# Regrouping the transpose rounds of the selected and window attention stage by KV head, with the gate-coefficient blocks packed into the free places of those rounds

A Trainium2 kernel in raw Bass, reviewed for correctness before it was run.

## The reference

~~~python
import math
import jax
import jax.numpy as jnp
from jax import lax
import numpy as np
D_MODEL = 1024
BATCH = 1
SEQ = 1024
DEPTH = 1
D_SSM = D_MODEL // 2
SSM_GROUP = 16
N_SSM_GROUPS = D_SSM // SSM_GROUP
SSM_STATE = 64
HEAD_DIM = 64
D_ATTN = D_MODEL - D_SSM
N_HEADS = D_ATTN // HEAD_DIM
N_KV_HEADS = 2
GQA = N_HEADS // N_KV_HEADS
D_KV = N_KV_HEADS * HEAD_DIM
D_IN = D_SSM + D_ATTN + 6 * D_KV + 3 * N_HEADS
CMP_BLOCK = 32
CMP_STRIDE = 16
SEL_BLOCK = 64
SEL_TOPK = 16
N_LOCAL_BLOCKS = 2
WINDOW = 512
Q_BLOCK = 128
N_BUCKETS = 32
MAX_DISTANCE = 128
N_GROUPS = 4
EXPERTS_PER_GROUP = 8
TOPK_EXPERT = 2
D_EXPERT = D_MODEL // 4
EPS = 1e-6
NEG = -1e30
BIG = 1e9
kernel_name = 'hymba_s5_nsa_hier_moe_block'
def _rmsnorm(x, g):
    x32 = x.astype(jnp.float32)
    y = x32 * lax.rsqrt(jnp.mean(x32 * x32, axis=-1, keepdims=True) + EPS)
    return (y * g.astype(jnp.float32)).astype(x.dtype)
def _t5_bucket(dist):
    n = jnp.maximum(dist, 0)
    max_exact = N_BUCKETS // 2
    nf = jnp.maximum(n, 1).astype(jnp.float32)
    large = max_exact + (jnp.log(nf / max_exact) / math.log(MAX_DISTANCE / max_exact)
                         * (N_BUCKETS - max_exact)).astype(jnp.int32)
    large = jnp.minimum(large, N_BUCKETS - 1)
    return jnp.where(n < max_exact, n, large)
def _masked_softmax(s, valid):
    p = jax.nn.softmax(jnp.where(valid, s, NEG), axis=-1)
    return jnp.where(valid, p, 0.0)
def _s5_mixer(u, a_re, a_im, b_re, b_im, c_re, c_im, d, log_dt, w_glu):
    bsz, seq, _ = u.shape
    f32 = jnp.float32
    u32 = u.astype(f32).reshape(bsz, seq, N_SSM_GROUPS, SSM_GROUP)
    lam = lax.complex(a_re.astype(f32), a_im.astype(f32))
    dt = jnp.exp(log_dt.astype(f32))[:, None]
    lam_bar = jnp.exp(lam * dt)
    b = lax.complex(b_re.astype(f32), b_im.astype(f32))
    b_bar = ((lam_bar - 1.0) / lam)[..., None] * b
    c = lax.complex(c_re.astype(f32), c_im.astype(f32))
    bu = jnp.einsum('blgh,gph->blgp', u32, b_bar)
    a = jnp.broadcast_to(lam_bar, bu.shape)
    def combine(left, right):
        a1, b1 = left
        a2, b2 = right
        return a1 * a2, a2 * b1 + b2
    _, states = lax.associative_scan(combine, (a, bu), axis=1)
    y = jnp.real(jnp.einsum('blgp,ghp->blgh', states, c)) + d.astype(f32) * u32
    y = jax.nn.gelu(y.reshape(bsz, seq, D_SSM)).astype(u.dtype)
    ya, yb = jnp.split(y @ w_glu, 2, axis=-1)
    return ya * jax.nn.sigmoid(yb)
def _nsa_mixer(q, k_cmp, v_cmp, k_sel, v_sel, k_win, v_win, gates,
               cmp_pos, cmp_w1, cmp_w2, rel_bias):
    f32 = jnp.float32
    bsz, seq = q.shape[:2]
    dtype = q.dtype
    scale = HEAD_DIM ** -0.5
    q = q.reshape(bsz, seq, N_KV_HEADS, GQA, HEAD_DIM)
    kvs = [a.reshape(bsz, seq, N_KV_HEADS, HEAD_DIM) for a in (k_cmp, v_cmp, k_sel, v_sel, k_win, v_win)]
    k_cmp, v_cmp, k_sel, v_sel, k_win, v_win = kvs
    bias_tab = rel_bias.astype(f32).reshape(N_BUCKETS, N_KV_HEADS, GQA)
    t = jnp.arange(seq)
    n_cmp = (seq - CMP_BLOCK) // CMP_STRIDE + 1
    cidx = np.arange(n_cmp)[:, None] * CMP_STRIDE + np.arange(CMP_BLOCK)[None, :]
    def compress(kv, i):
        blocks = kv[:, cidx] + cmp_pos[i][None, None, :, None, :]
        hid = jax.nn.gelu(jnp.einsum('bnlhd,lde->bnhe', blocks, cmp_w1[i]))
        return jnp.einsum('bnhe,ef->bnhf', hid, cmp_w2[i])
    kc = compress(k_cmp, 0)
    vc = compress(v_cmp, 1)
    cmp_end = jnp.asarray(cidx[:, -1])
    dist_c = t[:, None] - cmp_end[None, :]
    valid_c = dist_c >= 0
    bias_c = bias_tab[_t5_bucket(dist_c)].transpose(2, 3, 0, 1)
    s_c = jnp.einsum('bthgd,bnhd->bhgtn', q, kc).astype(f32) * scale + bias_c
    p_c = _masked_softmax(s_c, valid_c)
    o_cmp = jnp.einsum('bhgtn,bnhd->bthgd', p_c.astype(dtype), vc)
    n_sel = seq // SEL_BLOCK
    cs = np.arange(n_cmp)[:, None] * CMP_STRIDE
    ss = np.arange(n_sel)[None, :] * SEL_BLOCK
    overlap = np.clip(np.minimum(cs + CMP_BLOCK, ss + SEL_BLOCK) - np.maximum(cs, ss), 0, None) / CMP_BLOCK
    overlap = jnp.asarray(overlap, dtype=f32)
    imp = jnp.einsum('bhgtn,nj->bhtj', p_c, overlap)
    j = jnp.arange(n_sel)[None, :]
    blk_t = (t // SEL_BLOCK)[:, None]
    forced = (j == 0) | ((j <= blk_t) & (j > blk_t - N_LOCAL_BLOCKS))
    future = j > blk_t
    imp = jnp.where(forced, BIG, jnp.where(future, -BIG, imp))
    n_top = min(SEL_TOPK, n_sel)
    _, sel_idx = lax.top_k(imp, n_top)
    k_blk = k_sel.reshape(bsz, n_sel, SEL_BLOCK, N_KV_HEADS, HEAD_DIM).transpose(0, 3, 1, 2, 4)
    v_blk = v_sel.reshape(bsz, n_sel, SEL_BLOCK, N_KV_HEADS, HEAD_DIM).transpose(0, 3, 1, 2, 4)
    pad = ((0, 0), (WINDOW, 0), (0, 0), (0, 0))
    k_win_p = jnp.pad(k_win, pad)
    v_win_p = jnp.pad(v_win, pad)
    bi = jnp.arange(bsz)[:, None, None, None]
    hi = jnp.arange(N_KV_HEADS)[None, :, None, None]
    inner = jnp.arange(SEL_BLOCK)
    win_off = jnp.arange(Q_BLOCK + WINDOW) - WINDOW
    n_sk = n_top * SEL_BLOCK
    def query_block(c):
        t0 = c * Q_BLOCK
        tq = t0 + jnp.arange(Q_BLOCK)
        qc = lax.dynamic_slice_in_dim(q, t0, Q_BLOCK, axis=1)
        ic = lax.dynamic_slice_in_dim(sel_idx, t0, Q_BLOCK, axis=2)
        ks = k_blk[bi, hi, ic].reshape(bsz, N_KV_HEADS, Q_BLOCK, n_sk, HEAD_DIM)
        vs = v_blk[bi, hi, ic].reshape(bsz, N_KV_HEADS, Q_BLOCK, n_sk, HEAD_DIM)
        pos_s = (ic[..., None] * SEL_BLOCK + inner).reshape(bsz, N_KV_HEADS, Q_BLOCK, n_sk)
        dist_s = tq[None, None, :, None] - pos_s
        bias_s = jnp.moveaxis(bias_tab[_t5_bucket(dist_s), hi], -1, 2)
        s_s = jnp.einsum('bqhgd,bhqsd->bhgqs', qc, ks).astype(f32) * scale + bias_s
        p_s = _masked_softmax(s_s, (dist_s >= 0)[:, :, None])
        o_s = jnp.einsum('bhgqs,bhqsd->bqhgd', p_s.astype(dtype), vs)
        kw = lax.dynamic_slice_in_dim(k_win_p, t0, Q_BLOCK + WINDOW, axis=1)
        vw = lax.dynamic_slice_in_dim(v_win_p, t0, Q_BLOCK + WINDOW, axis=1)
        pos_w = t0 + win_off
        dist_w = tq[:, None] - pos_w[None, :]
        valid_w = (dist_w >= 0) & (dist_w < WINDOW) & (pos_w[None, :] >= 0)
        bias_w = bias_tab[_t5_bucket(dist_w)].transpose(2, 3, 0, 1)
        s_w = jnp.einsum('bqhgd,bkhd->bhgqk', qc, kw).astype(f32) * scale + bias_w
        p_w = _masked_softmax(s_w, valid_w)
        o_w = jnp.einsum('bhgqk,bkhd->bqhgd', p_w.astype(dtype), vw)
        return o_s, o_w
    o_sel, o_win = lax.map(query_block, jnp.arange(seq // Q_BLOCK))
    def unblock(o):
        return jnp.moveaxis(o, 0, 1).reshape(bsz, seq, N_KV_HEADS, GQA, HEAD_DIM)
    g = jax.nn.sigmoid(gates.astype(f32)).reshape(bsz, seq, N_KV_HEADS, GQA, 3).astype(dtype)
    o = g[..., 0:1] * o_cmp + g[..., 1:2] * unblock(o_sel) + g[..., 2:3] * unblock(o_win)
    return o.reshape(bsz, seq, D_ATTN)
def _hier_moe(h, rg_w, rg_b, re_w, re_b, w_gate, w_up, w_down):
    f32 = jnp.float32
    bsz, seq, d = h.shape
    ht = h.reshape(-1, d)
    pg = jax.nn.softmax((ht @ rg_w + rg_b).astype(f32), axis=-1)
    g_val, g_idx = lax.top_k(pg, 1)
    le = (jnp.einsum('td,ode->toe', ht, re_w) + re_b).astype(f32)
    le = jnp.take_along_axis(le, g_idx[:, :, None], axis=1)[:, 0]
    pe = jax.nn.softmax(le, axis=-1)
    e_val, e_idx = lax.top_k(pe, TOPK_EXPERT)
    e_val = e_val / jnp.sum(e_val, axis=-1, keepdims=True)
    w = g_val * e_val
    coef = jnp.sum(jax.nn.one_hot(e_idx, EXPERTS_PER_GROUP, dtype=f32) * w[..., None], axis=1)
    out = jnp.zeros_like(ht)
    for o in range(N_GROUPS):
        c_o = jnp.where(g_idx == o, coef, 0.0).astype(h.dtype)
        hid = jax.nn.silu(jnp.einsum('td,edf->tef', ht, w_gate[o])) * jnp.einsum('td,edf->tef', ht, w_up[o])
        out = out + jnp.einsum('tef,efd->td', hid * c_o[:, :, None], w_down[o])
    return out.reshape(bsz, seq, d)
def setup_inputs(seed: int = 0) -> dict:
    key = jax.random.key(seed)
    ks = jax.random.split(key, 28)
    def nrm(k, shape, scale):
        return scale * jax.random.normal(k, shape, dtype=jnp.float32)
    L = DEPTH
    G, P, H = N_SSM_GROUPS, SSM_STATE, SSM_GROUP
    return {
        'x': nrm(ks[0], (BATCH, SEQ, D_MODEL), 1.0),
        'norm1_g': 1.0 + nrm(ks[1], (L, D_MODEL), 0.02),
        'norm2_g': 1.0 + nrm(ks[2], (L, D_MODEL), 0.02),
        'final_g': 1.0 + nrm(ks[3], (D_MODEL,), 0.02),
        'w_in': nrm(ks[4], (L, D_MODEL, D_IN), D_MODEL ** -0.5),
        'w_out': nrm(ks[5], (L, D_SSM + D_ATTN, D_MODEL), (D_SSM + D_ATTN) ** -0.5),
        'ssm_a_re': -0.5 + nrm(ks[6], (L, G, P), 0.01),
        'ssm_a_im': math.pi * jnp.arange(P, dtype=jnp.float32)[None, None, :] + nrm(ks[7], (L, G, P), 0.01),
        'ssm_b_re': nrm(ks[8], (L, G, P, H), (0.5 / H) ** 0.5),
        'ssm_b_im': nrm(ks[9], (L, G, P, H), (0.5 / H) ** 0.5),
        'ssm_c_re': nrm(ks[10], (L, G, H, P), (0.5 / P) ** 0.5),
        'ssm_c_im': nrm(ks[11], (L, G, H, P), (0.5 / P) ** 0.5),
        'ssm_d': nrm(ks[12], (L, G, H), 1.0),
        'ssm_log_dt': jax.random.uniform(ks[13], (L, G), dtype=jnp.float32,
                                         minval=math.log(1e-3), maxval=math.log(1e-1)),
        'ssm_w_glu': nrm(ks[14], (L, D_SSM, 2 * D_SSM), D_SSM ** -0.5),
        'cmp_pos': nrm(ks[15], (L, 2, CMP_BLOCK, HEAD_DIM), 0.02),
        'cmp_w1': nrm(ks[16], (L, 2, CMP_BLOCK, HEAD_DIM, HEAD_DIM), (CMP_BLOCK * HEAD_DIM) ** -0.5),
        'cmp_w2': nrm(ks[17], (L, 2, HEAD_DIM, HEAD_DIM), HEAD_DIM ** -0.5),
        'rel_bias': nrm(ks[18], (N_BUCKETS, N_HEADS), 0.5),
        'router_g_w': nrm(ks[19], (L, D_MODEL, N_GROUPS), D_MODEL ** -0.5),
        'router_g_b': nrm(ks[20], (L, N_GROUPS), 0.01),
        'router_e_w': nrm(ks[21], (L, N_GROUPS, D_MODEL, EXPERTS_PER_GROUP), D_MODEL ** -0.5),
        'router_e_b': nrm(ks[22], (L, N_GROUPS, EXPERTS_PER_GROUP), 0.01),
        'exp_w_gate': nrm(ks[23], (L, N_GROUPS, EXPERTS_PER_GROUP, D_MODEL, D_EXPERT), D_MODEL ** -0.5),
        'exp_w_up': nrm(ks[24], (L, N_GROUPS, EXPERTS_PER_GROUP, D_MODEL, D_EXPERT), D_MODEL ** -0.5),
        'exp_w_down': nrm(ks[25], (L, N_GROUPS, EXPERTS_PER_GROUP, D_EXPERT, D_MODEL), D_EXPERT ** -0.5),
    }
def reference(x, norm1_g, norm2_g, final_g, w_in, w_out, ssm_a_re, ssm_a_im, ssm_b_re, ssm_b_im,
              ssm_c_re, ssm_c_im, ssm_d, ssm_log_dt, ssm_w_glu, cmp_pos, cmp_w1, cmp_w2, rel_bias,
              router_g_w, router_g_b, router_e_w, router_e_b, exp_w_gate, exp_w_up, exp_w_down):
    o_q = D_SSM
    o_kv = D_SSM + D_ATTN
    o_g = o_kv + 6 * D_KV
    for l in range(DEPTH):
        h = _rmsnorm(x, norm1_g[l])
        z = h @ w_in[l]
        u_ssm = z[..., :o_q]
        q = z[..., o_q:o_kv]
        k_cmp, v_cmp, k_sel, v_sel, k_win, v_win = jnp.split(z[..., o_kv:o_g], 6, axis=-1)
        gates = z[..., o_g:]
        y_ssm = _s5_mixer(u_ssm, ssm_a_re[l], ssm_a_im[l], ssm_b_re[l], ssm_b_im[l],
                          ssm_c_re[l], ssm_c_im[l], ssm_d[l], ssm_log_dt[l], ssm_w_glu[l])
        y_attn = _nsa_mixer(q, k_cmp, v_cmp, k_sel, v_sel, k_win, v_win, gates,
                            cmp_pos[l], cmp_w1[l], cmp_w2[l], rel_bias)
        x = x + jnp.concatenate([y_ssm, y_attn], axis=-1) @ w_out[l]
        h = _rmsnorm(x, norm2_g[l])
        x = x + _hier_moe(h, router_g_w[l], router_g_b[l], router_e_w[l], router_e_b[l],
                          exp_w_gate[l], exp_w_up[l], exp_w_down[l])
    return _rmsnorm(x, final_g)
_drawn_inputs = setup_inputs
def setup_inputs(seed=0):
    import zlib
    import numpy as np
    out = dict(_drawn_inputs(seed))
    spreads = {}
    factors = {'norm1_g': 2.764,
     'final_g': 9.041,
     'ssm_a_re': 64.0,
     'cmp_pos': 10.549,
     'router_g_b': 20.438,
     'router_e_b': 14.583,
     'norm2_g': 3.429,
     'ssm_a_im': 3.291,
     'ssm_b_re': 4.794,
     'ssm_b_im': 4.429,
     'ssm_c_re': 4.357,
     'ssm_c_im': 4.263,
     'ssm_log_dt': 3.47}
    for name, (base, spread) in spreads.items():
        noise = np.random.default_rng([zlib.crc32(name.encode()), seed]).standard_normal(out[name].shape)
        drawn = base * np.exp(spread * noise) if base else spread * noise
        out[name] = jnp.asarray(drawn.astype(out[name].dtype))
    for name, factor in factors.items():
        out[name] = (out[name] * factor).astype(out[name].dtype)
    return out
~~~

## The kernel before

This version passed the check below.

Parts that the change does not touch are left out, as marked.

~~~python
import itertools
import math
from contextlib import ExitStack
import numpy as np
import concourse.bass as bass
from concourse import mybir
F32 = mybir.dt.float32
I32 = mybir.dt.int32
ALU = mybir.AluOpType
ACT = mybir.ActivationFunctionType
AX = mybir.AxisListType
P = 128
T = 1024
D = 1024
NT = T // P
KD = D // P
EPS = 1e-6
MASKED = -1e30
GROUPS, GH, STATE, STEPS = 32, 16, 64, 8
GL = GROUPS // 2
CHUNKS = T // STEPS
HEADS, KV, HD = 8, 2, 64
GQA = HEADS // KV
CMP_BLOCK, CMP_STRIDE, WINDOW = 32, 16, 512
NCMP = (T - CMP_BLOCK) // CMP_STRIDE + 1
BUCKETS, MAX_DIST = 32, 128
NEAR = 2 * P
BIAS_W = WINDOW + P
O_KV, O_GATE, D_IN = 1024, 1792, 1816
NG, EPG, E, DE = 4, 8, 32, 256
UN, WBUFS = 4, 6
ORDER = "FFFFPPFFPPPSPSSPSSSPSSSS"
FIXED = (0, 1, 2, 16, 17, 18)
RANKED, FULL = E // 2 - 3, 5
EXPERT = [2 * EPG * (n % (2 * EPG) // EPG) + EPG * (n // (2 * EPG)) + n % EPG for n in range(E)]
COLS = len(FIXED) + 2 * FULL + RANKED - FULL
SLOT_TILES_EXTRA = 21
OVER_IDS = 24
LISTS_AT = 2
DIRECT = 2
DUMMY = T
NEAR_W = NEAR + P
NC = NCMP + 1
CMP_TM = NC + 8 * (NT - 1)
CMP_Y = CMP_TM + 7
BIAS_COLS = NEAR_W + CMP_STRIDE * CMP_Y
# ... lines 47 to 108 left out
def stage_project(nc, d, m, psum, sem, sb):
# ... lines 110 to 165 left out
    with nc.Block() as block:
# ... lines 167 to 273 left out
        def _(pe):
# ... lines 275 to 316 left out
            def job(k):
# ... lines 318 to 321 left out
                elif k == 2:
                    pe.wait_ge(w_loaded[0], 16 * w_dmas[0])
                if load and jobs[k - 1][1] != load:
                    pe.wait_ge(w_loaded[load % 2], 16 * w_dmas[load])
                if k >= 4:
# ... lines 327 to 363 left out
        def _(dve):
            chain = Chain(dve, chain_s, m.get("chained", 0))
            V = nc.vector
            def transposed(i):
# ... lines 368 to 417 left out
def inverse_root(nc, chain, out, root, ss, t):
    V = nc.vector
# ... lines 420 to 427 left out
def s5_parameters(nc, dve, chain, m, s5, bri, cri, tmp, psum, s5_in, raw_t, exp_in, exp_out, rows_done, rows_stored):
    V = nc.vector
# ... lines 430 to 577 left out
def stage_s5(nc, d, m, psum, sem, sb):
    V = nc.vector
# ... lines 580 to 628 left out
    with nc.Block() as block:
# ... lines 630 to 680 left out
        def _(pe):
# ... lines 682 to 721 left out
            def outputs(n):
                pe.wait_ge(turned, n + 1)
                for k in range(4):
                    gl = 4 * n + k
                    for ri in range(2):
                        for gh in range(2):
                            half = slice(gh * 64, gh * 64 + 64)
                            ins = nc.tensor.matmul(y_bank(2 * n + gh)[:, k * P:k * P + P], ring(s, gl)[half, ri],
                                                   m["m2"][half, ri, gl, GH:], start=False, stop=k == 3 and ri == 1)
                            if k == 3 and ri == 1:
                                ins.then_inc(y_done, 1)
            def late_q(n, c0, c1):
                if n == 0 and c0 == 0:
                    pe.wait_ge(m["q_again"], 16 * 8)
                if n >= 2 and c0 == 0:
                    pe.wait_ge(q_out, n - 1)
                for c in range(c0, c1):
# ... lines 739 to 831 left out
def stage_compress(nc, d, m, psum, sem, sb):
    V = nc.vector
    rows_d = m["bias_rows"]
    pt = m["x1"][:, 0:2, 0:512].rearrange("p c (h q) -> p c h q", h=GQA)
    ctm = sb("ctm", [P, HEADS, CMP_TM])
    w1, flipped = m["w1"], m["flipped"]
    win = m["wout"][:].rearrange("p a b -> p (a b)")[:, 0:4096].rearrange("p (i l v n) -> p i l v n", i=2, v=KV, n=NC)
    w2 = sb("w2", [HD, 2, HD])
    posraw = sb("posraw", [2 * CMP_BLOCK, 2, HD])
# ... lines 841 to 843 left out
    vc = sb("vc", [P, P])
    sc = m["x1"][:, 2:5, 0:512].rearrange("p c (h v n) -> p c h v n", h=GQA, v=KV)
    stat = sb("cmp_stat", [P, 3, 4, GQA, KV])
    pos_in, zeroed = sem("cmp_pos_in"), m["zeroed"]
    ctm_in = sem("ctm_in")
# ... lines 849 to 852 left out
    qk_done, s_taken, s_ready, e_done = sem("c_qk_done"), sem("c_s_taken"), sem("c_s_ready"), sem("c_e_done")
    t_done, t_out, pv_done, o_out = sem("c_t_done"), sem("c_t_out"), sem("c_pv_done"), sem("c_o_out")
    scaled = sem("c_scaled")
    flip_done, flip_out = sem("flip_done"), sem("flip_out")
# ... lines 857 to 860 left out
    with nc.Block() as block:
        @block.sync
        def _(sp):
            for v in range(KV):
                sp.dma_start(posraw[:, v], d["cmp_pos"][0].rearrange("i l e -> (i l) e")).then_inc(pos_in, 16)
            for i in range(2):
# ... lines 867 to 883 left out
        def _(act):
# ... lines 885 to 905 left out
            act.wait_ge(zeroed, 2)
            for v in range(KV):
                half = slice(v * HD, v * HD + HD)
                nc.scalar.copy(kc[half, v * NC:v * NC + NC], psum[3][0:HD, v * NC:v * NC + NC]).then_inc(kv_out, 1)
# ... lines 910 to 913 left out
            def taken(c):
                act.wait_ge(pv_done, c + 1)
                nc.scalar.copy(m["oat"][:, :, c * P:c * P + P], psum[0].rearrange("p (h q) -> p h q", h=GQA)
                               ).then_inc(o_out, 1)
            gate(2)
            exps(0)
            for c in range(NT):
# ... lines 921 to 923 left out
                if c >= 2:
                    act.wait_ge(pv_done, c - 1)
                nc.scalar.copy(pt[:, c % 2], psum[3].rearrange("p (h q) -> p h q", h=GQA)).then_inc(t_out, 1)
                for n, part in after_tile[c]:
                    if part:
# ... lines 929 to 934 left out
        def _(pe):
# ... lines 936 to 954 left out
            def scores(c):
                if c >= 2:
                    pe.wait_ge(s_taken, c - 1)
                for h in range(GQA):
                    ins = nc.tensor.matmul(psum[1 + c % 2][:, h * P:h * P + P], m["qt"][:, h, c * P:c * P + P], kc[:],
                                           start=True, stop=True)
                ins.then_inc(qk_done, 1)
            def outputs(c):
# ... lines 963 to 965 left out
                nc.tensor.matmul(psum[0], vc[:], pt[:, c % 2].rearrange("p h q -> p (h q)"), start=True, stop=True
                                 ).then_inc(pv_done, 1)
            pe.wait_ge(m["wglu_in"], 16)
            for part in (1, 0):
                glu(0, part)
            pe.wait_ge(pos_in, 16 * (KV + 2))
            nc.tensor.transpose(psum[0][:, 0:2 * CMP_BLOCK], posraw[:].rearrange("p v e -> p (v e)"),
                                m["ident"][0:2 * CMP_BLOCK, 0:2 * CMP_BLOCK]).then_inc(pos_t, 1)
# ... lines 974 to 991 left out
            for c in range(NT):
# ... lines 993 to 997 left out
                if c >= 1:
                    pe.wait_ge(t_out, c)
                for h in range(GQA):
                    ins = nc.tensor.transpose(psum[3][:, h * P:h * P + P],
                                              sc[:, c % 3, h].rearrange("p v n -> p (v n)"), m["ident"])
# ... lines 1003 to 1009 left out
        def _(dve):
            chain = Chain(dve, chain_s, m.get("chained", 0))
            for i, name in enumerate(("kct", "vct")):
                for odd in range(2):
                    half = slice(odd * HD, odd * HD + HD)
                    for v in range(KV):
                        src = m[name][v * HD:v * HD + HD, odd:odd + 1]
                        src = bass.AP(tensor=src.tensor, offset=src.offset,
                                      ap=[list(src.ap[0]), [2, CMP_BLOCK // 2], [CMP_STRIDE, NCMP]])
                        chain.note(V.tensor_copy(win[half, i, :, v, 0:NCMP], src))
                dve.wait_ge(pos_t, 1)
                for odd in range(2):
                    half = slice(odd * HD, odd * HD + HD)
                    chain.note(V.tensor_copy(win[half, i, :, :, NCMP],
                                             bc(psum[0][half, i * CMP_BLOCK + odd:(i + 1) * CMP_BLOCK:2], KV, 2)))
                chain.sync()
                dve.sem_inc(win_ready, 1)
            dve.wait_ge(ctm_in, 16 * NT)
            def scored(c):
# ... lines 1029 to 1032 left out
                m0 = 8 * (NT - 1 - c)
                V.tensor_tensor(s, psum[1 + c % 2].rearrange("p (h v n) -> p h v n", h=GQA, v=KV),
                                ctm[:, :, m0:m0 + NC].rearrange("p (v h) n -> p h v n", v=KV), ALU.add).then_inc(s_taken, 1)
                dve.wait_ge(s_taken, c + 1)
                if c >= 3:
                    dve.wait_ge(s_ready, c - 2)
                V.tensor_reduce(stat[:, c % 3, 0], s, axis=AX.X, op=ALU.max).then_inc(max_done, 1)
            def factors(c):
# ... lines 1041 to 1043 left out
                chain(V.reciprocal(inverse, total))
                gate = m["gates"][:, c].rearrange("p (v h b) -> p h v b", v=KV, h=GQA)[:, :, :, 0]
                chain(V.tensor_tensor(factor, inverse, gate, ALU.mult))
                if c == 0:
                    chain(V.tensor_scalar(factor, factor, m["seen"], None, ALU.mult))
                V.tensor_tensor(sc[:, c % 3], sc[:, c % 3], bc(factor, NC, 3), ALU.mult).then_inc(scaled, 1)
            def gated(n):
                dve.wait_ge(th_done, n + 1)
                dve.wait_ge(glu_done, 2 * n + 2)
                V.scalar_tensor_tensor(m["ys"][:, n // 2, (n % 2) * 512:(n % 2) * 512 + 512], th[:, n % 2], 1.0, psum[4 + n % 2],
                                       ALU.add, ALU.mult).then_inc(glu_out, 1)
            gated(0)
            gated(1)
            scored(0)
            for c in range(NT):
                if c + 1 < NT:
                    scored(c + 1)
                factors(c)
                for n in {0: (2,), 1: (3,), 2: (4,), 4: (5,), 6: (6,), 7: (7,)}.get(c, ()):
                    gated(n)
            m["chained"] = chain.n
def stage_attend(nc, d, m, psum, sem, sb):
    V = nc.vector
    prob = m["prob"]
    pt = [m["pt0"], m["pt1"]]
    low = sb("low", [P, 2, KV, 2])
    mix_coef = sb("mix_coef", [P, 2, HEADS])
    wide = sb("mix_wide", [P, 2, 512])
    sums = m["sums"]
    qk_done, low_done, e_done = sem("qk_done"), sem("low_done"), sem("e_done")
    t_done, t_out, pv_done = sem("t_done2"), [sem("t_out_act"), sem("t_out_dve")], sem("pv_done")
    coef_done, wide_done = sem("coef_done"), sem("wide_done")
    o_out, o_ready = m["o_out"], m["o_ready"]
    chain_s = m["chain_s"]
    def blocks(c, br):
        return list(range(0 if br == 0 else max(0, c - WINDOW // P), c + 1))
    units = []
    for c in range(NT):
        for brs in ([(0, 1)] if c < 4 else [(0,), (1,)]):
            units += [(c, i, brs) for i in range(GQA)]
    parts = [[(v, j) for v in range(KV) for j in range(len(brs))] for _, _, brs in units]
    passes = [0]
    for ps in parts:
        passes.append(passes[-1] + len(ps))
    def cols(u, v, j):
        return v * T + j * 512
    def pieces(u):
        c, _, brs = units[u]
        return [(v, j, br, n, kb) for v in range(KV) for j, br in enumerate(brs) for n, kb in enumerate(blocks(c, br))]
    rounds, rounds_of, of_unit, mixed_by = [], [], [], {}
    for u, (c, i, brs) in enumerate(units):
        items = [("p", u, n, piece) for n, piece in enumerate(pieces(u))]
        last = len(items)
        for k in [u - 1] * (u > 0) + [u] * (u == len(units) - 1):
            c0, i0, brs0 = units[k]
            if i0 == GQA - 1:
                for br in brs0:
                    items += [("w", (c0, br), n, None) for n in range(4)]
                    mixed_by[c0, br] = (len(rounds) + (len(items) - 1) // 8, k)
        rounds_of.append(list(range(len(rounds), len(rounds) - (-len(items) // 8))))
        of_unit.append(rounds_of[-1][:-(-last // 8)])
        rounds += [items[n:n + 8] for n in range(0, len(items), 8)]
    mixes = list(mixed_by)
    BOTH, ON_ACT, ON_DVE = ((0,), (1,)), ((0, 1), ()), ((), (0, 1))
    halves_of = []
    for u, (c, _, _) in enumerate(units):
        halves_of += [BOTH if c < 2 else ON_DVE if n else ON_ACT for n in range(len(rounds_of[u]))]
    outs = [list(itertools.accumulate(1 if h[e] else 0 for h in halves_of)) for e in range(2)]
    def evicted(eng, r):
        for e in range(2):
            if halves_of[r][e]:
                eng.wait_ge(t_out[e], outs[e][r])
    mixed = [[(c, br) for br in brs] if i == GQA - 1 else [] for c, i, brs in units]
    with nc.Block() as block:
        @block.sync
        def _(sp):
            sp.dma_start(m["wout"][:, 0:4], d["w_out"][0, 0:512].rearrange("(k p) n -> p k n", p=P)).then_inc(m["wout_in"], 16)
            for v in range(KV):
                src = d["w_out"][0, 512 + v * 256:768 + v * 256].rearrange("(i e) n -> e i n", e=HD)
                sp.dma_start(m["wout"][v * HD:v * HD + HD, 4:8], src).then_inc(m["wout_in"], 16)
            sp.dma_start(m["x1"][:], d["x"][0].rearrange("(i p) n -> p i n", p=P)).then_inc(m["x_in"], 16)
            sp.dma_start(m["g2"], d["norm2_g"][0].rearrange("(p k) -> p k", k=KD)).then_inc(m["r_in"], 16)
            sp.dma_start(m["rw"][:, :, 0:NG], d["router_g_w"][0].rearrange("(p k) n -> p k n", k=KD)).then_inc(m["r_in"], 16)
            for g in range(NG):
                sp.dma_start(m["rw"][:, :, NG + g * EPG:NG + g * EPG + EPG],
                             d["router_e_w"][0, g].rearrange("(p k) n -> p k n", k=KD)).then_inc(m["r_in"], 16)
            sp.dma_start(m["rb"][:, 0:NG], bc(d["router_g_b"][0], P, 0)).then_inc(m["r_in"], 16)
            sp.dma_start(m["rb"][:, NG:], bc(d["router_e_b"][0].rearrange("g e -> (g e)"), P, 0)).then_inc(m["r_in"], 16)
        @block.gpsimd
        def _(gp):
            for n, (c, br) in enumerate(mixes):
                if c and not br:
                    add_branches(nc, gp, m, c - 1)
                gp.wait_ge(coef_done, n + 1)
                if c:
                    gp.wait_ge(t_done, mixed_by[c - 1, br][0] + 1)
                nc.gpsimd.tensor_copy(wide[:, br].rearrange("p (i v e) -> p i v e", i=GQA, v=KV),
                                      bc(mix_coef[:, br].rearrange("p (v i) -> p i v", v=KV), HD, 3)).then_inc(wide_done, 1)
        def half_bank(h, n):
            return psum[4 + h][:, n * HD:n * HD + HD]
        def of_half(blocks, h):
            return blocks.rearrange("p (n g q) -> p n g q", g=2, q=HD)[:, :, h]
        def evict(eng, copy, r, e):
            if not halves_of[r][e]:
                return
            eng.wait_ge(t_done, r + 1)
            at = 0
            for (kind, whose), items in itertools.groupby(rounds[r], lambda item: item[:2]):
                items = list(items)
                n0, w = items[0][2], len(items)
                if kind == "w":
                    c, br = whose
                    if c:
                        eng.wait_ge(o_out, 2 * c - 1 + br)
                    out = m["mix_bt"][:, br, n0 * P:(n0 + w) * P]
                else:
                    if whose >= 2:
                        eng.wait_ge(pv_done, whose - 1)
                    out = pt[whose % 2][:, n0 * P:(n0 + w) * P]
                for h in halves_of[r][e]:
                    bank = psum[4 + h].rearrange("p (n q) -> p n q", q=HD)
                    ins = copy(of_half(out, h), bank[:, at:at + w])
                at += w
            ins.then_inc(t_out[e], 1)
        @block.scalar
        def _(act):
            def exps(u, v):
                c, i, brs = units[u]
                for j, br in enumerate(brs):
                    n, at, h = len(blocks(c, br)) * P, cols(u, v, j), v * GQA + i
                    act.wait_ge(low_done, passes[u] + v * len(brs) + j + 1)
                    nc.scalar.activation(prob[:, u % 2, at:at + n], prob[:, u % 2, at:at + n], ACT.Exp, bias=low[:, u % 2, v, j:j + 1],
                                         scale=-1.0, accum_out=sums[:, br, c, h:h + 1]).then_inc(e_done, 1)
            exps(0, 0)
            exps(0, 1)
            for u in range(len(units)):
                evict(act, nc.scalar.copy, rounds_of[u][0], 0)
                if u + 1 < len(units):
                    exps(u + 1, 0)
                for r in rounds_of[u][1:]:
                    evict(act, nc.scalar.copy, r, 0)
                if u + 1 < len(units):
                    exps(u + 1, 1)
        @block.tensor
        def _(pe):
            def scores(u):
                c, i, brs = units[u]
                if len(brs) == 2:
                    spans = [(j, blocks(c, br)[0] * P, (c + 1) * P, br) for j, br in enumerate(brs)]
                else:
                    b = blocks(c, brs[0])
                    cut = b[-1] * P + P - 512
                    spans = [(0, b[0] * P, cut, brs[0]), (1, cut, cut + 512, brs[0])]
                for n, (j, k0, k1, br) in enumerate(spans):
                    c0 = 512 - (k1 - k0) if len(brs) == 1 else 0
                    keys = m["kst"] if br == 0 else m["kwt"]
                    for v in range(KV):
                        half = slice(v * HD, v * HD + HD)
                        if n == 0 and u:
                            pe.wait_ge(low_done, passes[u] if v else passes[u - 1] + len(parts[u - 1]) // 2)
                        ins = nc.tensor.matmul(psum[2 * v + j][:, c0:c0 + k1 - k0], m["qt"][half, i, c * P:c * P + P],
# ... lines 1205 to 1207 left out
            def transposes(u, rs):
                for r in rs:
                    if r >= 1:
                        evicted(pe, r - 1)
                    for n, (kind, whose, at, piece) in enumerate(rounds[r]):
                        if kind == "w":
                            if at == 0 or n == 0:
                                pe.wait_ge(wide_done, mixes.index(whose) + 1)
                            src = wide[:, whose[1], at * P:at * P + P]
                        else:
                            v, j, _, k, _ = piece
                            if k == 0 or n == 0:
                                pe.wait_ge(e_done, passes[u] + v * len(units[u][2]) + j + 1)
                            src = prob[:, u % 2, cols(u, v, j) + k * P:cols(u, v, j) + k * P + P]
                        for h in range(2):
# ... lines 1223 to 1225 left out
            def outputs(u):
                c, i, brs = units[u]
                evicted(pe, of_unit[u][-1])
                if i == 0 and c:
                    for br in brs:
                        pe.wait_ge(o_out, 2 * c - 1 + br)
                here = pieces(u)
                where = {(v, j, n): at for at, (v, j, _, n, _) in enumerate(here)}
                for j, br in enumerate(brs):
                    vals = m["vs"] if br == 0 else m["vw"]
                    b = blocks(c, br)
                    for n, kb in enumerate(b):
                        for v in range(KV):
                            half, at = slice(v * HD, v * HD + HD), where[v, j, n]
                            ins = nc.tensor.matmul(psum[6 + br][half, i * P:i * P + P], vals[:, kb, half],
                                                   pt[u % 2][:, at * P:at * P + P], start=n == 0, stop=n == len(b) - 1)
                ins.then_inc(pv_done, 1)
            scores(0)
            for u in range(len(units)):
                if u + 1 < len(units):
                    scores(u + 1)
                transposes(u, rounds_of[u][0:1])
                if u >= 1:
                    outputs(u - 1)
                transposes(u, rounds_of[u][1:])
            outputs(len(units) - 1)
        @block.vector
        def _(dve):
            chain = Chain(dve, chain_s, m.get("chained", 0))
            def lowest(out, scores, bias, start, least):
                return V.tensor_tensor_reduce(out, scores, bias, 1.0, start, ALU.add, ALU.min, least)
            def biased(u, v):
                c, i, brs = units[u]
                if u >= 2:
                    dve.wait_ge(t_done, of_unit[u - 2][-1] + 1)
                out = prob[:, u % 2]
                dve.wait_ge(qk_done, 2 * u + v + 1)
                if len(brs) == 2:
                    n = (c + 1) * P
                    for j in range(2):
                        at = cols(u, v, j)
                        lowest(out[:, at:at + n], psum[2 * v + j][:, 0:n], m["near"][:, v * GQA + i, BIAS_W - n:], 3.0e38,
                               low[:, u % 2, v, j:j + 1]).then_inc(low_done, 1)
                    return
                n = len(blocks(c, brs[0])) * P
                at, bias = cols(u, v, 0), m["near"][:, v * GQA + i]
                got = m["banks"][:, (v + 1) * 1024 - n:(v + 1) * 1024]
                if brs[0] == 0:
                    lowest(out[:, at:at + n].rearrange("p (r k) -> p r k", r=2), got.rearrange("p (r k) -> p r k", r=2),
                           zeros_then(m["zeros"], bias, n // 2), 3.0e38, low[:, u % 2, v, 0:1]).then_inc(low_done, 1)
                else:
                    lowest(out[:, at:at + n], got, bias, 3.0e38, low[:, u % 2, v, 0:1]).then_inc(low_done, 1)
            def coefficients(u):
                c, i, brs = units[u]
                for br in brs:
                    dve.wait_ge(e_done, passes[u + 1])
                    if c:
                        dve.wait_ge(wide_done, mixes.index((c - 1, br)) + 1)
                    chain(V.reciprocal(mix_coef[:, br], sums[:, br, c]))
                    gates = m["gates"][:, c].rearrange("p (h b) -> p b h", b=3)
                    V.tensor_tensor(mix_coef[:, br], mix_coef[:, br], gates[:, 1 + br], ALU.mult).then_inc(coef_done, 1)
            biased(0, 0)
            biased(0, 1)
            for u in range(len(units)):
                if mixed[u]:
                    coefficients(u)
                if u + 1 < len(units):
                    biased(u + 1, 0)
                evict(dve, V.tensor_copy, rounds_of[u][0], 1)
                if u + 1 < len(units):
                    biased(u + 1, 1)
                for r in rounds_of[u][1:]:
                    evict(dve, V.tensor_copy, r, 1)
                if u and mixed[u - 1]:
                    dve.wait_ge(pv_done, u)
                    for c, br in mixed[u - 1]:
                        r = mixed_by[c, br][0]
                        evicted(dve, r)
                        mix(nc, dve, m, psum, c, br)
            m["chained"] = chain.n
def zeros_then(zeros, bias, n):
    last = bias[:, BIAS_W - n:]
    return bass.AP(tensor=zeros.tensor, offset=zeros.offset, ap=[list(zeros.ap[0]), [last.offset - zeros.offset, 2], [1, n]])
def mix(nc, dve, m, psum, c, br):
    if c:
        dve.wait_ge(m["o_ready"] if br else m["o_half"], c)
    nc.vector.tensor_tensor(m["mix_tmp"][:, br], psum[6 + br], m["mix_bt"][:, br], ALU.mult).then_inc(m["o_out"], 1)
def add_branches(nc, gp, m, c):
    tile = (slice(None), slice(None), slice(c * P, c * P + P))
    for br in range(2):
        gp.wait_ge(m["o_out"], 2 * c + br + 1)
        if br:
            gp.wait_ge(m["o_half"], c + 1)
        out = (m["oat"], m["at"])[br][tile]
        nc.gpsimd.tensor_tensor(out, m["oat"][tile], m["mix_tmp"][:, br].rearrange("p (b q) -> p b q", b=GQA), ALU.add
                                ).then_inc(m[("o_half", "o_ready")[br]], 1)
def routing_tiles(sb):
    r = {n: sb("r_" + n, [P, NT]) for n in "gmax gsum l1 l2 x inv ms".split()}
    r["gsel"] = sb("gsel", [P, NT, NG])
    r["gt"] = sb("gt", [P, NT, NG])
    r["le"] = sb("le", [P, NT, EPG])
    r["lt"] = sb("lt", [P, NT, EPG])
    r["lw"] = sb("lw", [P, 3, NG, EPG])
    r["oh"] = sb("oh", [P, 2, NT, EPG])
    r["pick"] = sb("pick", [P, 2, NT, E])
    r["sel"] = sb("sel", [P, NT, E])
    r["cum"] = sb("cum", [P, NT, E])
    r["prod"] = sb("prod", [P, 2, NT, E])
    r["ch"] = {n: sb("c_" + n, [P, 2, NT]) for n in "pos val q col adj ov m main row t".split()}
    r["pos"], r["cnt"] = sb("pos", [P, NT, E]), sb("cnt", [P, E])
    r["first_hot"] = sb("first_hot", [P, 2, NT, 2, len(FIXED)])
    return r
def gather_rows(nc, m, n, at, last_row):
    nc.gpsimd.indirect_dma_start(m["xg"][:, n % UN], None, m["xn_rows"], bass.IndirectOffsetOnAxis(m["tok"][:, at:at + 1], 0),
                                 bounds_check=last_row, oob_is_err=False).then_inc(m["rows_in"][n % UN], 16)
def last_row_register(gp, name):
    r = gp.alloc_register(name)
    gp.reg_mov(r, T - 1)
    return gp.snap(r, min_val=0, max_val=T - 1)
def output_engines(nc, d, m, psum, sem, sb):
    V = nc.vector
    xn = [m["mix_bt"][:].rearrange("p b n -> p (b n)"), m["mix_tmp"][:].rearrange("p b n -> p (b n)")]
    h2t = m["h2t"]
    ss = sb("ss2", [P, NT])
# ... lines 1350 to 1370 left out
    def on_pool(gp):
        add_branches(nc, gp, m, NT - 1)
        last_row = m["last_row"] = last_row_register(gp, "last_row")
        gp.wait_ge(o_done, 2 * NT)
# ... lines 1375 to 1429 left out
    def on_tensor(pe):
# ... lines 1431 to 1465 left out
        def slots(t0, t1, n):
            pe.wait_ge(hot_ready, n)
            for i in range(t0, t1):
                for k in range(2):
                    ins = nc.tensor.matmul(list_ps, row_hot[:, k, i], first_hot[:, k, i].rearrange("p w e -> p (w e)"),
                                           start=k + i == 0, stop=k == 1 and i == NT - 1)
            if t1 == NT:
                ins.then_inc(list_done, 1)
# ... lines 1474 to 1491 left out
    def on_vector(dve):
# ... lines 1493 to 1579 left out
        def early():
# ... lines 1581 to 1587 left out
            dve.sem_inc(hot_ready, 1)
        mix(nc, dve, m, psum, NT - 1, 1)
        residual(0, 0)
        residual(0, 1)
# ... lines 1592 to 1632 left out
def plan():
# ... lines 1634 to 1639 left out
    order = [lists[kind].pop(0) for kind in ORDER]
    assert not statics and not singles and not pairs and len(order) == COLS
    passes = [(col, [], halves) for col, _, halves in order]
    loads = []
    for fixed in (True, False):
        for n, (_, experts, _) in enumerate(order):
            for what in experts:
                if (what[0] == "fixed") == fixed:
                    passes[n][1].append(len(loads))
                    loads.append((what, n))
    return passes, loads
def buffer_of(j):
# ... lines 1652 to 1663 left out
def stage_moe(nc, d, m, psum, sem, sb, out):
    V = nc.vector
    out_sync, out_pool, out_scalar, out_tensor, out_vector = output_engines(nc, d, m, psum, sem, sb)
    passes, loads = plan()
    NP = len(passes)
    COLS_ALL = COLS + SLOT_TILES_EXTRA
# ... lines 1670 to 1711 left out
    list_ps = psum[4 + (LISTS_AT + 1) % 2]
    nth = [sum(buffer_of(i) == buffer_of(j) for i in range(j + 1)) for j in range(len(loads))]
    gathered = [sum(i % UN == n % UN for i in range(n + 1)) for n in range(NP)]
    over_w = 1 + max(nth[j] for j in range(len(loads)) if buffer_of(j) == 0)
    over_x = 1 + max(gathered[n] for n in range(0, NP, UN))
    over_st = (NP + 1) // 2
    first = NP - DIRECT
    assert all(n % UN for n in range(first, NP))
    assert all(buffer_of(j) not in (0, 5) for n in range(first, NP) for j in passes[n][1])
    assert not any(passes[n][2] & passes[n - 1][2] for n in range(first - 1, NP))
    homes = ([wgu[0].rearrange("p a k f -> p (a k f)")[:, i * D:i * D + D] for i in range(4)]
             + [wd[0][:, i] for i in range(2)] + [m["spare"][:, i * D:i * D + D] for i in range(2)])
    by_norm = [("x", i) for i in range(NT)] + [("z", i) for i in range(DIRECT)]
    on_vector = (("x", 1), ("x", 2))
    on_scalar = [what for what in by_norm if what not in on_vector]
    nth_square = {what: k + 1 for k, what in enumerate(on_scalar)}
    vector_squared = sem("vector_squared")
    groups = [slice(0, 2), slice(2, 4), slice(4, 8), slice(8, 10)]
    z_banks = {first: (6, 7), first + 1: (0, 1)}
    assert all(len(passes[n][1]) == 1 for n in z_banks)
    nth_norm = {what: k + 1 for k, what in enumerate(by_norm)}
    column = {what: slice(k, k + 1) for k, what in enumerate(by_norm)}
    def z_rows(n):
        b = z_banks[n][0]
# ... lines 1736 to 1738 left out
    def scatter(gp, n):
        at, _, halves = passes[n]
        gp.wait_ge(s["y_act"], n + 1)
        gp.wait_ge(s["y_dve"], n + 1)
        if n and halves & passes[n - 1][2]:
            gp.wait_ge(stored[(n - 1) % 2], 16 * ((n - 1) // 2 + 1))
        nc.gpsimd.indirect_dma_start(m["x_rows"], bass.IndirectOffsetOnAxis(m["tok"][:, at:at + 1], 0), y[:, n % 2], None,
# ... lines 1746 to 1824 left out
    def act_y(act, n, p, before):
        act.wait_ge(s["y_done"], n + 1)
        if before is not None:
            act.wait_ge(stored[p], before)
        nc.scalar.copy(y[:, p, 0:512], psum[6]).then_inc(s["y_act"], 1)
# ... lines 1830 to 1838 left out
    def dve_y(dve, n, p, before):
        dve.wait_ge(s["y_done"], n + 1)
        if before is not None:
            dve.wait_ge(stored[p], before)
        V.tensor_copy(y[:, p, 512:], psum[7]).then_inc(s["y_dve"], 1)
    def act_square(act, what, at, again=0):
        kind, i = what
        if kind == "x":
            act.wait_ge(last_in[i][0], last_in[i][1] + 16 * again)
# ... lines 1848 to 1851 left out
        if at > 2:
            act.wait_ge(ss_done, at - 2)
        nc.scalar.activation(junk[:, at % 2], src, ACT.Square, accum_out=ss[:, column[what]]).then_inc(ss_done, 1)
    def dve_square(dve, i, k):
        dve.wait_ge(last_in[i][0], last_in[i][1])
        V.tensor_tensor_reduce(dve_junk[:, k], homes[i], homes[i], 1.0, 0.0, ALU.mult, ALU.add, ss[:, column["x", i]]
                               ).then_inc(vector_squared, 1)
    def act_roots(act, cols, at, others=0):
# ... lines 1860 to 1862 left out
        nc.scalar.activation(root[:, cols], ss[:, cols], ACT.Sqrt, bias=m["eps"], scale=1.0 / D).then_inc(root_done, 1)
    def dve_scaled(what):
        kind, i = what
        src, dst = (homes[i], homes[i]) if kind == "x" else (z_rows(first + i), xg[:, (first + i) % UN])
        V.scalar_tensor_tensor(dst, src, rstd[:, column[what]], m["fg"], ALU.mult, ALU.mult).then_inc(o_done, 1)
    def rows_out(n):
        return 16 * (n // 2) if n >= 2 else None
# ... lines 1870 to 1881 left out
    with nc.Block() as block:
        @block.sync
        def _(sp):
# ... lines 1885 to 1889 left out
            for j in range(len(FIXED), len(loads)):
                what, n = loads[j]
                at = what[1] * RANKED + what[2]
                e = sp.value_load(m["ids"][0:1, at:at + 1], min_val=0, max_val=E - 1)
                sp.wait_ge(s["gu"], loads[load_before(j)][1] + 1)
                load_gate_up(nc, d, m, sp, e, buffer_of(j))
                if j > len(FIXED):
                    down(j - 1, last)
                last = e
            down(len(loads) - 1, last)
            sp.wait_ge(lists_ready, 2)
            for k in range(2):
# ... lines 1902 to 1929 left out
        def _(gp):
            out_pool(gp)
            limits.append(m["last_row"])
            for n in range(2, UN):
                gather(n)
# ... lines 1935 to 2060 left out
        def _(dve):
# ... lines 2062 to 2069 left out
            def reduce(o, a, op):
                chain(V.tensor_reduce(o, a, axis=AX.X, op=op))
            c = {n: t[:].rearrange("p k i -> p (k i)") for n, t in ch.items()}
            dve.wait_ge(m["xn_stored"][1], 16 * NT // 2)
            def row_hots(name):
# ... lines 2075 to 2214 left out
def build(nc, d, out):
    with ExitStack() as ctx:
        banks = ctx.enter_context(nc.psum_tensor("banks", [P, 8 * 512], F32))
        psum = [banks[:, i * 512:(i + 1) * 512] for i in range(8)]
        def sem(name):
            return ctx.enter_context(nc.semaphore(name))
        def allocator(stack):
            return lambda name, shape, dt=F32: stack.enter_context(nc.sbuf_tensor(name, shape, dt))
# ... lines 2223 to 2238 left out
        m["bias_rows"] = nc.dram_tensor("bias_rows", (HEADS, BIAS_COLS), F32, kind="Internal").ap()
        m["xn_rows"] = nc.dram_tensor("xn_rows", (T, D), F32, kind="Internal").ap()
        m["x_rows"] = nc.dram_tensor("x_rows", (T, D), F32, kind="Internal").ap()
# ... lines 2242 to 2326 left out
INPUTS = ['x', 'norm1_g', 'norm2_g', 'final_g', 'w_in', 'w_out', 'ssm_a_re', 'ssm_a_im', 'ssm_b_re', 'ssm_b_im',
          'ssm_c_re', 'ssm_c_im', 'ssm_d', 'ssm_log_dt', 'ssm_w_glu', 'cmp_pos', 'cmp_w1', 'cmp_w2', 'rel_bias',
          'router_g_w', 'router_g_b', 'router_e_w', 'router_e_b', 'exp_w_gate', 'exp_w_up', 'exp_w_down']
def kernel(**inputs):
# ... lines 2331 to 2337 left out
    d = {name: nc.dram_tensor(f"in_{name}", a.shape, F32, kind="ExternalInput").ap() for name, a in given.items()}
    out = nc.dram_tensor("out_0", (1, T, D), F32, kind="ExternalOutput").ap()
# ... lines 2340 to 2343 left out
~~~

## The change

From tile 2 on, each unit's probability blocks are now split into one transpose round per KV head, so the first round needs only the first head's exponentials. The gate-coefficient blocks ("w" items) go into a waiting list. They fill spare places in the eight-block rounds and get an extra round only when the next tile of the branch is due or at the last unit. The mixes follow the round that completes their blocks, and Pool widens the coefficients before adding the earlier tile's branches for later tiles.

~~~diff
--- before.py
+++ after.py
@@ -1089,32 +1089,46 @@
         return v * T + j * 512
     def pieces(u):
         c, _, brs = units[u]
         return [(v, j, br, n, kb) for v in range(KV) for j, br in enumerate(brs) for n, kb in enumerate(blocks(c, br))]
-    rounds, rounds_of, of_unit, mixed_by = [], [], [], {}
+    BOTH, ON_ACT, ON_DVE = ((0,), (1,)), ((0, 1), ()), ((), (0, 1))
+    rounds, halves_of, rounds_of, of_unit, mixed_by = [], [], [], [], {}
+    last_unit = {(c, br): u for u, (c, _, brs) in enumerate(units) for br in brs}
+    first_unit = {(c, br): u for u, (c, i, brs) in enumerate(units) for br in brs if i == 0}
+    waiting = []
     for u, (c, i, brs) in enumerate(units):
         items = [("p", u, n, piece) for n, piece in enumerate(pieces(u))]
-        last = len(items)
-        for k in [u - 1] * (u > 0) + [u] * (u == len(units) - 1):
-            c0, i0, brs0 = units[k]
-            if i0 == GQA - 1:
-                for br in brs0:
-                    items += [("w", (c0, br), n, None) for n in range(4)]
-                    mixed_by[c0, br] = (len(rounds) + (len(items) - 1) // 8, k)
-        rounds_of.append(list(range(len(rounds), len(rounds) - (-len(items) // 8))))
-        of_unit.append(rounds_of[-1][:-(-last // 8)])
-        rounds += [items[n:n + 8] for n in range(0, len(items), 8)]
-    mixes = list(mixed_by)
-    BOTH, ON_ACT, ON_DVE = ((0,), (1,)), ((0, 1), ()), ((), (0, 1))
-    halves_of = []
-    for u, (c, _, _) in enumerate(units):
-        halves_of += [BOTH if c < 2 else ON_DVE if n else ON_ACT for n in range(len(rounds_of[u]))]
+        here = [items] if c < 2 else [[it for it in items if it[3][0] == v] for v in range(KV)]
+        of_unit.append(list(range(len(rounds), len(rounds) + len(here))))
+        while c >= 2 and waiting and len(here[1]) < 8:
+            here[1].append(waiting.pop(0))
+        while c >= 2 and waiting and first_unit.get((waiting[0][1][0] + 1, waiting[0][1][1]), len(units)) <= u and len(here[0]) < 8:
+            here[0].append(waiting.pop(0))
+        late = [it for it in waiting if first_unit.get((it[1][0] + 1, it[1][1]), len(units)) <= u]
+        waiting = waiting[len(late):]
+        done = [("w", (c, br), n, None) for br in brs for n in range(4)] if i == GQA - 1 else []
+        if u == len(units) - 1:
+            late, waiting = waiting + done, []
+        else:
+            waiting += done
+        at_dve = [ON_DVE] if c == 0 else [BOTH] if c == 1 else [ON_ACT, BOTH if here[1][-1][0] == "w" or late else ON_DVE]
+        halves_of += at_dve + [BOTH] * -(-len(late) // 8)
+        here += [late[n:n + 8] for n in range(0, len(late), 8)]
+        rounds_of.append(list(range(len(rounds), len(rounds) + len(here))))
+        for r, items in enumerate(here):
+            for it in items:
+                if it[0] == "w":
+                    mixed_by[it[1]] = (len(rounds) + r, u)
+        rounds += here
+    mixes = list(last_unit)
+    mixed = [[(c, br) for br in brs] if i == GQA - 1 else [] for c, i, brs in units]
+    mix_after = [[what for what in mixes if mixed_by[what][1] == u and u > last_unit[what]] for u in range(len(units))]
+    assert sum(map(len, mix_after)) == len(mixes) - 1 and not waiting
     outs = [list(itertools.accumulate(1 if h[e] else 0 for h in halves_of)) for e in range(2)]
     def evicted(eng, r):
         for e in range(2):
             if halves_of[r][e]:
                 eng.wait_ge(t_out[e], outs[e][r])
-    mixed = [[(c, br) for br in brs] if i == GQA - 1 else [] for c, i, brs in units]
     with nc.Block() as block:
         @block.sync
         def _(sp):
             sp.dma_start(m["wout"][:, 0:4], d["w_out"][0, 0:512].rearrange("(k p) n -> p k n", p=P)).then_inc(m["wout_in"], 16)
@@ -1131,15 +1145,17 @@
             sp.dma_start(m["rb"][:, NG:], bc(d["router_e_b"][0].rearrange("g e -> (g e)"), P, 0)).then_inc(m["r_in"], 16)
         @block.gpsimd
         def _(gp):
             for n, (c, br) in enumerate(mixes):
-                if c and not br:
+                if 0 < c < 4 and not br:
                     add_branches(nc, gp, m, c - 1)
                 gp.wait_ge(coef_done, n + 1)
                 if c:
                     gp.wait_ge(t_done, mixed_by[c - 1, br][0] + 1)
                 nc.gpsimd.tensor_copy(wide[:, br].rearrange("p (i v e) -> p i v e", i=GQA, v=KV),
                                       bc(mix_coef[:, br].rearrange("p (v i) -> p i v", v=KV), HD, 3)).then_inc(wide_done, 1)
+                if c >= 4 and not br:
+                    add_branches(nc, gp, m, c - 1)
         def half_bank(h, n):
             return psum[4 + h][:, n * HD:n * HD + HD]
         def of_half(blocks, h):
             return blocks.rearrange("p (n g q) -> p n g q", g=2, q=HD)[:, :, h]
@@ -1295,14 +1311,12 @@
                 if u + 1 < len(units):
                     biased(u + 1, 1)
                 for r in rounds_of[u][1:]:
                     evict(dve, V.tensor_copy, r, 1)
-                if u and mixed[u - 1]:
-                    dve.wait_ge(pv_done, u)
-                    for c, br in mixed[u - 1]:
-                        r = mixed_by[c, br][0]
-                        evicted(dve, r)
-                        mix(nc, dve, m, psum, c, br)
+                for c, br in mix_after[u]:
+                    dve.wait_ge(pv_done, last_unit[c, br] + 1)
+                    evicted(dve, mixed_by[c, br][0])
+                    mix(nc, dve, m, psum, c, br)
             m["chained"] = chain.n
 def zeros_then(zeros, bias, n):
     last = bias[:, BIAS_W - n:]
     return bass.AP(tensor=zeros.tensor, offset=zeros.offset, ap=[list(zeros.ap[0]), [last.offset - zeros.offset, 2], [1, n]])
~~~

## The check

The check is the build for the chip, then a run in the instruction-level simulator with its race detector on. The run must end, and the outputs must be finite and agree with the reference within bounds. The ways it can end:

A. it passes
B. a data race: two accesses to the same memory (SBUF, PSUM or DRAM) that nothing orders, a PSUM bank conflict among them
C. a semaphore race: a wait that different increments can meet, or an increment or clear that is not ordered with a wait and can change what the wait sees
D. deadlock or hang: instructions wait on each other for ever, whether the build finds the cycle, the simulator stops, or the run times out
E. NaN or inf turns up in an output or on the way
F. wrong values: finite, but they differ from the reference by more than the check allows
G. a read of memory that was never written or still holds another tile's data, or an access out of bounds
H. the build refuses the kernel: no space, an operand or instruction that the hardware rules do not allow, or a check of the builder such as low-precision accumulation
I. the chip stops the program with an error

## The review, before the run

**Schedule.** There are 48 units: tiles 0–3 take units 0–15 with both branches, and tiles 4–7 take four units per branch. `first_unit` is 4, 8, 12 for tiles 1–3, then 16/20, 24/28, 32/36 and 40/44 for tiles 4–7. Each round has at most eight items, which matches the 8 x 64 columns of `half_bank`.

**Mix order and `o_out`.** The mixes land after these units:
- (0,*) at unit 4, (1,*) at 8, (2,*) at 12
- (3,0) at 16, (3,1) at 18, (4,0) at 21, (4,1) at 25
- (5,0) at 29, (5,1) at 35, (6,0) at 37, (6,1) at 44, (7,0) at 46

That is 15 mixes in `mixes` order. The assert holds, and (7,1) stays with `output_engines`. The `2 * c - 1 + br` waits in `evict` and `outputs` always name a mix issued early enough; for example, `outputs(44)` runs in PE trip 45 and mix (6,1) ends DVE unit 44. Safe.

**Pool order.** For tiles 4 and up, `add_branches(c - 1)` follows the copy of `wide` for (c,0). It waits for mix (c-1,1) at units 18, 25, 35 and 44. `mix(c,0)` needs `o_half >= c`, and it comes later, at 21, 29, 37 and 46. No cycle.

**Evictions.** An `ON_DVE` last round does not wait for ACT's first round in `evicted(pe, of_unit[u][-1])`. However, PE already waited for that round before transposing the second one. Rounds that complete a mix's blocks are `BOTH`, and the `outs` counts are cumulative, so earlier ACT evictions are covered. Safe.

**`pt`, `prob`, `mix_bt`, `mix_tmp`.** Their reuse waits (`pv_done`, `t_done` of `of_unit[u - 2]`, `o_out`, `o_half`/`o_ready`) still cover the last user. Each v-half has contiguous block numbers, so the destination in `evict` is right.

**`e_done`.** The second head's round begins at n == 0 and waits. Safe.

**`wide`, written by Pool and read by PE.** The read is guarded by `if at == 0 or n == 0: pe.wait_ge(wide_done, ...)`. This works only if block 0 of a (tile, branch) is transposed before its other blocks, or if the round starts with a "w" item. The new packing fills `here[1]` first and `here[0]` second, while `here[0]` runs first.

Unit 8 (tile 2), worked out:
- Each head has six blocks. `waiting` holds (1,0) blocks 0–3, then (1,1) blocks 0–3.
- `here[1]` takes (1,0) blocks 0 and 1.
- `first_unit[(2,0)]` is 8, so `here[0]` takes (1,0) blocks 2 and 3, at positions 6 and 7.
- Round 9 is `here[0]`. Its "w" items have at = 2, 3 and n = 6, 7, so neither condition holds and PE does not wait.
- The wait for `wide_done >= 3` comes only in round 10, at block 0.

Pool writes all of `wide[:, 0]` for (1,0) after `coef_done >= 3`, which is raised by `coefficients(7)`. Other paths that could order this write before PE's read:
- PE's other waits up to round 9 are `low_done`, `evicted(8)` and `e_done` for unit 8; none descends from that Pool copy.
- `coefficients(7)` makes DVE wait only for `wide_done` 1 and 2.
- `o_half` 1 and `o_ready` 1 come from `add_branches(0)`, which Pool issues before the copy.

So nothing orders the write and the read. The previous list kept blocks in order, so block 0 always carried the wait.

The pattern returns at unit 16, where (3,0) block 3 is in the first round, and at unit 44 with (6,1) block 3.

In simulated time Pool may well finish first, since `biased(8, ...)` and the exponentials come in between. Values could then be right, but the accesses remain unordered and a race detector should report them. No earlier hang is visible before unit 8.

Least trusted place: the two `while c >= 2` fills together with the `at == 0 or n == 0` guard.

Chances: A 6%, B 85%, C 2%, D 3%, E 0.5%, F 2%, G 1%, H 0.5%, I 0%.

Forecast: B.

## The result

The version failed with a data race.

~~~text
RaceCondition: Single-core race (core 0)
READ(mix_wide) without proper synchronization with prior op WRITE(mix_wide) which is Pool instruction #59, but this READ is only synchronized with Pool instructions through #56.
Prior Instruction I-2439 :  PL TensorCopy wait:S[t_done2]>=6 out=[dt.float32@mix_wide_set:[[1024, 128], [1, 512]]] in=[dt.float32@mix_coef_set:[[16, 128], [1, 4], [4, 2], [0, 64]]]  update:S[wide_done]++1
Current Instruction I-3349 :  PE Matmult out=[dt.float32@banks_set+2432:[[4096, 128], [1, 64]]] in=[dt.float32@consts_set:[[942, 64], [1, 64]], dt.float32@mix_wide_set+256:[[1024, 64], [1, 128]]] start_tensor_calc=True stop_tensor_calc=True is_transpose=True tile_size=(64, 128) tile_position=(0, 0) 
~~~

## The repair

A later version passed the same check. Against the failing version:

~~~diff
--- before.py
+++ after.py
@@ -1221,19 +1221,19 @@
                                                keys[half, k0:k1], start=True, stop=True)
                         if n == 1:
                             ins.then_inc(qk_done, 1)
             def transposes(u, rs):
                 for r in rs:
                     if r >= 1:
                         evicted(pe, r - 1)
                     for n, (kind, whose, at, piece) in enumerate(rounds[r]):
                         if kind == "w":
-                            if at == 0 or n == 0:
+                            if n == 0 or rounds[r][n - 1][1] != whose:
                                 pe.wait_ge(wide_done, mixes.index(whose) + 1)
                             src = wide[:, whose[1], at * P:at * P + P]
                         else:
                             v, j, _, k, _ = piece
                             if k == 0 or n == 0:
                                 pe.wait_ge(e_done, passes[u] + v * len(units[u][2]) + j + 1)
                             src = prob[:, u % 2, cols(u, v, j) + k * P:cols(u, v, j) + k * P + P]
                         for h in range(2):
                             rows = slice(h * HD, h * HD + HD)
~~~

## Why

**The fault.** PE reads a `wide` block before waiting for the Pool copy that wrote it. The guard in `transposes` is:

`if at == 0 or n == 0:`

It waits on `wide_done` only for block 0 of a (tile, branch), or when a coefficient block opens a round. That was enough while the blocks of one (tile, branch) were listed in order. The change stopped listing them in order. `here[1].append(waiting.pop(0))` takes the earliest blocks, then `here[0].append(waiting.pop(0))` takes later ones, yet `here[0]` is the round that runs first.

**The rounds, counted.**
- Units 0–3 give rounds 0–3.
- Unit 4 gives rounds 4 and 5. Round 5 is the extra round that holds the (0,0) and (0,1) blocks.
- Units 5–7 give rounds 6–8.
- Unit 8 starts at round 9, with six probability blocks per head.
- The waiting list at unit 8 is (1,0) blocks 0–3, then (1,1) blocks 0–3. `here[1]` takes (1,0) blocks 0 and 1. `first_unit[(2,0)]` is 8, so `here[0]` takes (1,0) blocks 2 and 3.
- Round 9 therefore has at = 2 at n = 6 and at = 3 at n = 7. The guard is false for both. The wait for `wide_done >= 3` comes only in round 10, where block 0 stands.

**The message fits this place.**
- The read `mix_wide_set+256` is branch 0, at = 2, since 2 x 128 = 256.
- The output `banks_set+2432` is 4 x 512 + 6 x 64, which is bank 4 at n = 6 (h = 0).
- The write has no offset, so it is branch 0. It waits for `S[t_done2]>=6`. `mixed_by[0, 0][0]` is 5, so this is the copy for (1,0).

The last `wide_done` value PE had waited for was 2, in round 5, at block 0 of (0,1). In Pool's code the copy for (0,1) is followed by the two `tensor_tensor` calls of `add_branches(0)` and then the copy for (1,0). Counting those four calls alone gives #56, #57, #58 and #59. That agrees with "only synchronized with Pool instructions through #56", if the tool's numbers skip the waits, which is not shown.

No other route orders the pair. `coefficients(7)` makes DVE wait for no `wide_done` value above 2, so what PE learns through `low_done` stops short of the copy.

**The repair.** The one changed line is the guard:

`if n == 0 or rounds[r][n - 1][1] != whose:`

A probability item carries its unit number in place [1], and a coefficient item carries (tile, branch). The condition is thus true at the first coefficient block of each run of one (tile, branch) in a round. In round 9 at n = 6 it compares 8 with (1,0), and PE waits for `wide_done >= 3`. PE runs in order, so block 3 needs no wait of its own.

This is a cure. It puts a real dependency on the copy's own increment before the read, whatever the packing order. The same wait was already present one round later. It is met by the copy for (1,0), which needs `coefficients(7)`, `add_branches(0)` and round 5, all of which lie earlier, and the later version passed.

**Not settled.** By the same counting, unit 16 ((3,0) block 3) and unit 44 ((6,1) block 3) also put a later block in the first round. The run stopped at unit 8, so it does not show whether those reads would have been reported.

## On a chip

Yes, it could do harm: PE could transpose coefficients still holding tile 0's values, or half-written ones, and DVE would then mix tile 1 with the wrong factors, depending on timing. This rests on the code and on the Trainium skill's page "Trainium Architecture — The Big Picture", which says that engines run in parallel, synchronise only through semaphores, and that unsynchronised access to the same memory is a real hazard. It was not run on a chip.

## The review in hindsight

The forecast was right, and so was the place. The deciding step was to write out the items of unit 8 and test the unchanged guard on them: "Its "w" items have at = 2, 3 and n = 6, 7, so neither condition holds and PE does not wait." The tool's offsets, +256 and +2432, are exactly at = 2 and n = 6.

The review then looked for other paths that might order the pair and found none; `coefficients(7)`, for one, waits for no `wide_done` value above 2.

One small gap: the list "PE's other waits up to round 9 are `low_done`, `evicted(8)` and `e_done`" leaves out earlier waits that PE had already passed. These include `wide_done >= 2` in round 5 and the `o_out` waits in `outputs(4)`. Neither reaches the copy for (1,0), so the conclusion stands. The `wide_done >= 2` wait is the likely reason the tool says "through #56".

## What to carry to other kernels

When a change reorders or repacks a work list, look for unchanged consumer code that waits only on a chosen element, such as the first block or the first place of a round. Write out the rounds where the new order differs and check that the first read of each producer's output comes after a wait or a barrier that covers the write of that output. Tie the wait to the first use in issue order, not to index 0, as the repaired guard does.
